# One modulated layer with two FFNs, latent attention and RWKV mixing

A Trainium2 kernel in Tile, and a series of changes to it. Each change is traced through the code, then its result is given.

The kernel runs one layer over 1024 tokens of width 1024: a first FFN, a mixing stage made of latent attention and a chunked RWKV recurrence, an output projection and a second FFN with a final norm. Most large matmuls split their operands into a high and a low part and add three products in PSUM, in banks shared out by `banks`. The mixing stage interleaves eight `attention` calls with two `inverse32` calls and eight `inverse` calls, which read their input blocks from the DRAM tiles `k.xD` and pass blocks of the triangular inverses through the DRAM tiles `k.tD` and `k.fD`. `attention` stores its output rows to `k.oD`, and `out_proj` later loads, normalises and transposes them beside the RWKV half. Tile orders engines and DMAs by the tiles they access, and hands a tag's slot on only after every accessor of the earlier tile.

## The inputs

The reference program's inputs, by name, type and shape:

~~~text
x: float32 [1, 1024, 1024]
c: float32 [1, 1024]
positions: int32 [1, 1024]
w_mod: float32 [1, 1024, 9216]
b_mod: float32 [1, 9216]
ffn1_norm_g: float32 [1, 1024]
ffn1_w_gate: float32 [1, 1024, 2816]
ffn1_w_up: float32 [1, 1024, 2816]
ffn1_w_down: float32 [1, 2816, 1024]
mix_norm_g: float32 [1, 1024]
w_in: float32 [1, 1024, 2496]
q_norm_g: float32 [1, 384]
w_uq: float32 [1, 384, 768]
kv_norm_g: float32 [1, 256]
w_ukv: float32 [1, 256, 1024]
attn_out_norm_g: float32 [1, 512]
rwkv_shift_mix: float32 [1, 1792]
rwkv_w0: float32 [1, 512]
rwkv_w2: float32 [1, 64, 512]
rwkv_a0: float32 [1, 512]
rwkv_a2: float32 [1, 64, 512]
rwkv_g2: float32 [1, 128, 512]
rwkv_k_k: float32 [1, 512]
rwkv_k_a: float32 [1, 512]
rwkv_r_k: float32 [1, 8, 64]
rwkv_ln_w: float32 [1, 512]
rwkv_ln_b: float32 [1, 512]
w_out: float32 [1, 1024, 1024]
ffn2_norm_g: float32 [1, 1024]
ffn2_w_gate: float32 [1, 1024, 2816]
ffn2_w_up: float32 [1, 1024, 2816]
ffn2_w_down: float32 [1, 2816, 1024]
final_norm_g: float32 [1024]
~~~

## The kernel

This version passes the check below. Parts that the changes do not touch are left out, as marked.

~~~python
import math
from contextlib import ExitStack
import numpy as np
import concourse.bacc as bacc
import concourse.bass as bass
import concourse.tile as tile
from concourse import bass_utils, mybir
from concourse._compat import with_exitstack
from concourse.masks import make_identity
F32 = mybir.dt.float32
F32R = mybir.dt.float32r
I32 = mybir.dt.int32
AF = mybir.ActivationFunctionType
ALU = mybir.AluOpType
AX = mybir.AxisListType
PSUM = bass.MemoryType.PSUM
DRAM = bass.MemoryType.DRAM
P = 128
D = 1024
S = 1024
HB = 512
ND = D // P
DFF = 2816
NF = DFF // P
GROUPS = (4, 4, 4, 4, 3, 3)
EPS = 1e-6
GN_EPS = 64e-5
QL = 384
KVL = 256
NH = 4
NJ = 4
L = 64
NCH = S // L
MLA_COLS = QL + KVL + 64
KAPPA = math.exp(-0.5)
SCALE = (128 + 64) ** -0.5
PV_ROWS = (
# ... lines 38 to 42 left out
class Ctx:
    pass
def split(k, src, hi, lo, eng="act"):
    if eng == "act":
        k.nc.scalar.copy(out=hi, in_=src)
    elif eng == "pool":
        k.nc.gpsimd.tensor_copy(out=hi, in_=src)
    else:
        k.nc.vector.tensor_copy(out=hi, in_=src)
    k.nc.vector.tensor_tensor(out=lo, in0=src, in1=hi.bitcast(F32), op=ALU.subtract)
def mm3(k, out, lh, ll, rh, rl, first, last):
    k.nc.tensor.matmul(out, lhsT=lh, rhs=rh, start=first, stop=False)
    k.nc.tensor.matmul(out, lhsT=lh, rhs=rl, start=False, stop=False)
    k.nc.tensor.matmul(out, lhsT=ll, rhs=rh, start=False, stop=last)
def banks(k, stack, **tags):
    assert sum(n for n, _ in tags.values()) == 8
    k.psum = stack.enter_context(k.tc.tile_pool(name="psum", bufs=1, space=PSUM, reuse_waits="tile"))
    k.bank = {name: (tag, n) for tag, (n, names) in tags.items() for name in names.split()}
def ps(k, name):
    tag, n = k.bank[name]
    return k.psum.tile([P, HB], F32, name="ps_" + name, tag=tag, bufs=n)
def conditioning(k, pool):
    nc = k.nc
    crow = pool.tile([ND, P], F32, name="crow", tag="draw", bufs=2)
    nc.sync.dma_start(out=crow, in_=k.I["c"][0].rearrange("(r p) -> r p", p=P))
    k.cact = k.const.tile([P, ND], F32, name="cact")
    t = ps(k, "rows")
    nc.tensor.transpose(t[:, :ND], crow, k.ident[:ND, :ND])
    nc.scalar.activation(out=k.cact, in_=t[:, :ND], func=AF.Silu)
def load_vectors(k, pool):
    nc = k.nc
    k.off = {}
    rows = pool.tile([96, P], F32, name="rows", tag="sg", bufs=2)
# ... lines 76 to 85 left out
    brow = pool.tile([72, P], F32, name="brow", tag="sg", bufs=2)
    nc.scalar.dma_start(out=brow, in_=k.I["b_mod"][0].rearrange("(r p) -> r p", p=P))
    return rows, brow
def turn_vectors(k, rows, brow):
    nc = k.nc
    k.pv = k.const.tile([P, 96], F32, name="pv")
    k.bmod = k.const.tile([P, 72], F32, name="bmod")
    t = ps(k, "rows")
    nc.tensor.transpose(t[:, :96], rows, k.ident[:96, :96])
    nc.vector.tensor_copy(out=k.pv, in_=t[:, :96])
    t = ps(k, "brow")
    nc.tensor.transpose(t[:, :72], brow, k.ident[:72, :72])
    nc.vector.tensor_copy(out=k.bmod, in_=t[:, :72])
def vec(k, name, n=None, first=0):
    n = dict(PV_ROWS)[name] if n is None else n
    at = k.off[name] + first
    return k.pv[:, at : at + n]
def mod_load(k, pool, v, kt, tags, b=None):
    rows = k.I["w_mod"][0, kt * P : (kt + 1) * P, v * D : (v + 1) * D]
    if tags:
        w = pool.tile([P, D], F32, name="wmod", tag=tags[kt % len(tags)], bufs=4)
    else:
        w = pool.tile([P, HB], F32, name="wmod", tag="wm", bufs=k.wm)
        rows = rows[:, b * HB : (b + 1) * HB]
    k.nc.sync.dma_start(out=w, in_=rows)
    return w
def mod_finish(k, v, then):
    m = k.mod[:, v, :]
    k.nc.vector.tensor_tensor(out=m, in0=m, in1=k.bmod[:, v * 8 : (v + 1) * 8], op=ALU.add)
    if then:
        then()
def mod_steps(k, pool, v, then=None, tags=None):
    nc = k.nc
    acc = []
    def load(kt, b):
        if not acc:
            t = pool.tile([P, D], F32, name="macc", tag="macc", bufs=1)
            acc.extend((t[:, :HB], t[:, HB:]))
        w = mod_load(k, pool, v, kt, tags, b)
        parts = ((acc[0], w[:, :HB]), (acc[1], w[:, HB:])) if tags else ((acc[b], w),)
        c = k.cact[:, kt : kt + 1]
        for s, x in parts:
            if kt == 0:
                nc.vector.tensor_scalar(out=s, in0=x, scalar1=c, scalar2=None, op0=ALU.mult)
            else:
                nc.vector.scalar_tensor_tensor(out=s, in0=x, scalar=c, in1=s, op0=ALU.mult, op1=ALU.add)
    def finish():
        for b in range(2):
            t = ps(k, "mod")
            for i in range(4):
                nc.tensor.transpose(t[:, i * P : (i + 1) * P], acc[b][:, i * P : (i + 1) * P], k.ident)
            nc.vector.tensor_reduce(
                out=k.mod[:, v, 4 * b : 4 * b + 4], in_=t.rearrange("p (a q) -> p a q", q=P), axis=AX.X, op=ALU.add
            )
        mod_finish(k, v, then)
# ... lines 141 to 159 left out
def gain(k, name, v):
    nc = k.nc
    nc.vector.scalar_tensor_tensor(
        out=k.gs[name], in0=k.mod[:, v, :], scalar=1.0, in1=vec(k, name), op0=ALU.add, op1=ALU.mult
    )
class SumSq:
    def __init__(self, k, pool, eng=None):
        self.k, self.pool, self.eng = k, pool, eng or k.nc.gpsimd
        self.acc = pool.tile([P, HB], F32, name="nacc", tag="nacc", bufs=1)
        self.first = True
    def add(self, h):
        nc = self.k.nc
        if self.first:
            nc.scalar.activation(out=self.acc, in_=h, func=AF.Square)
            self.first = False
        else:
            sq = self.pool.tile([P, HB], F32, name="nsq", tag="wm", bufs=self.k.wm)
            nc.scalar.activation(out=sq, in_=h, func=AF.Square)
            self.eng.tensor_tensor(out=self.acc, in0=self.acc, in1=sq, op=ALU.add)
def rstd(k, pool, ss):
    nc = k.nc
    t = ps(k, "norm")
    nc.tensor.matmul(t, lhsT=k.ones, rhs=ss.acc, start=True, stop=True)
    r = pool.tile([P, HB], F32, name="nr", tag="nr", bufs=1)
    nc.scalar.activation(out=r, in_=t, func=AF.Sqrt, scale=1.0 / D, bias=k.eps)
    nc.vector.reciprocal(out=r, in_=r)
    return r
def norm_mod(k, pool, r, h, half, name, sh, u):
    nc = k.nc
    for d in range(ND):
        t = pool.tile([P, HB], F32, name="nt", tag="wm", bufs=k.wm)
        hi, lo = u[d][half]
        g, b = k.gs[name][:, d : d + 1], k.mod[:, sh, d : d + 1]
        if d % 2:
            nc.gpsimd.tensor_tensor(out=t, in0=h[d][half], in1=r, op=ALU.mult)
            nc.scalar.activation(out=t, in_=t, func=AF.Identity, scale=g, bias=b)
            split(k, t, hi, lo)
        else:
            nc.vector.scalar_tensor_tensor(out=t, in0=h[d][half], scalar=g, in1=r, op0=ALU.mult, op1=ALU.mult)
            nc.scalar.activation(out=hi, in_=t, func=AF.Identity, bias=b)
            nc.vector.scalar_tensor_tensor(
                out=lo, in0=t, scalar=b, in1=hi.bitcast(F32), op0=ALU.add, op1=ALU.subtract
            )
def u_tiles(k, pool, halves=(0, 1)):
    out = [[None, None] for _ in range(ND)]
    for a in halves:
        for d in range(ND):
            out[d][a] = tuple(pool.tile([P, HB], F32R, name=f"u{d}_{a}{s}", tag=f"u{d}_{a}{s}") for s in "hl")
    return out
def h_tiles(k, pool):
    return [[pool.tile([P, HB], F32, name=f"h{d}_{a}", tag=f"h{d}_{a}") for a in range(2)] for d in range(ND)]
def load_x(k, pool, a):
    x = []
    for b in range(4):
        t0 = a * HB + b * P
        x.append([pool.tile([P, HB], F32, name="x", tag=("hh", "hl")[a], bufs=9) for _ in range(2)])
        for q in range(2):
            k.nc.sync.dma_start(out=x[b][q], in_=k.I["x"][0, t0 : t0 + P, q * HB : (q + 1) * HB])
    return x
def turn_x(k, x, h, a, ss):
    nc = k.nc
    for d in range(ND):
        t = ps(k, "x")
        for b in range(4):
            c = slice((d % 4) * P, (d % 4 + 1) * P)
            nc.tensor.transpose(t[:, b * P : (b + 1) * P], x[b][d // 4][:, c], k.ident)
        if d % 2:
            nc.scalar.copy(out=h[d][a], in_=t)
        else:
            nc.vector.tensor_copy(out=h[d][a], in_=t)
        ss.add(h[d][a])
def ffn(k, u, h, wg, wu, wd, gt, pool, final, done, background=(), first=None):
    nc = k.nc
    background = list(background)
    def weights(f):
        out = []
        for w in (wg, wu):
            raw = pool.tile([P, ND, P], F32, name="wraw", tag="wraw", bufs=2)
            nc.sync.dma_start(out=raw, in_=w[0, :, f * P : (f + 1) * P].rearrange("(a p) q -> p a q", p=P))
            hi = pool.tile([P, ND, P], F32R, name="wh", tag="wh", bufs=4)
            lo = pool.tile([P, ND, P], F32R, name="wl", tag="wl", bufs=4)
            split(k, raw, hi, lo)
            out.append((hi, lo))
        return out
    def up(f, a, w, hid):
# ... lines 245 to 251 left out
        s = pool.tile([P, HB], F32, name="sg", tag="sg", bufs=2)
        nc.scalar.activation(out=s, in_=p2[0], func=AF.Silu)
        nc.vector.tensor_tensor(out=s, in0=s, in1=p2[1], op=ALU.mult)
        hh = pool.tile([P, HB], F32R, name="hh", tag="hh", bufs=9)
        hl = pool.tile([P, HB], F32R, name="hl", tag="hl", bufs=9)
        split(k, s, hh, hl)
        hid[f, a] = (hh, hl)
    def down(f0, n, hid, d, halves, last):
        raw = pool.tile([P, 4, P], F32, name="draw", tag="draw", bufs=2)
        src = wd[0, f0 * P : (f0 + n) * P, d * P : (d + 1) * P].rearrange("(a p) q -> p a q", p=P)
        nc.sync.dma_start(out=raw[:, :n, :], in_=src)
        hi = pool.tile([P, 4, P], F32R, name="dh", tag="dh", bufs=2)
        lo = pool.tile([P, 4, P], F32R, name="dl", tag="dl", bufs=2)
        split(k, raw[:, :n, :], hi[:, :n, :], lo[:, :n, :])
        for a in halves:
            t = ps(k, "dn")
# ... lines 268 to 303 left out
def half_gate(k, v):
    k.nc.vector.tensor_scalar(out=k.mod[:, v, :], in0=k.mod[:, v, :], scalar1=0.5, scalar2=None, op0=ALU.mult)
def store_out(k, pool, ss, h, half, gb):
# ... lines 307 to 311 left out
    r = pool.tile([P, 4], F32, name="fr", tag="fr", bufs=2)
    nc.scalar.activation(out=r, in_=t[:, :4], func=AF.Sqrt, scale=1.0 / D, bias=k.eps)
    nc.vector.reciprocal(out=r, in_=r)
    for b in range(4):
        for q in range(2):
# ... lines 317 to 319 left out
            o = pool.tile([P, HB], F32, name="o", tag="wm", bufs=k.wm)
# ... lines 321 to 326 left out
MAGIC = 12582912.0
NP2 = NCH // 2
HL = L // 2
def pieces(v, bits, n):
    out = []
    for _ in range(n - 1):
        q = 2.0 ** (math.floor(math.log2(v)) - bits + 1)
        p = math.floor(v / q) * q
        out.append(p)
        v -= p
    return out + [float(np.float32(v))]
def trig(k, pool, a):
    nc = k.nc
    tl = lambda name: pool.tile([P, HB], F32, name=name, tag="wm", bufs=k.wm)
    pi = pool.tile([P, HB], I32, name="pi", tag="wm", bufs=k.wm)
    nc.sync.dma_start(out=pi, in_=k.I["positions"][0:1, a * HB : (a + 1) * HB].broadcast_to([P, HB]))
    r = pool.tile([P, HB], F32, name="tr_r", tag="nr", bufs=1)
# ... lines 344 to 352 left out
    s = tl("tr_s")
    nc.scalar.activation(out=s, in_=r, func=AF.Sin)
    nc.vector.tensor_scalar(out=s, in0=s, scalar1=k.cst[:, 1:2], scalar2=None, op0=ALU.mult)
    nc.sync.dma_start(out=k.sinD[a], in_=s)
    nc.scalar.activation(out=r, in_=r, func=AF.Abs)
    c = tl("tr_c")
    nc.scalar.activation(out=c, in_=r, func=AF.Sin, scale=-1.0, bias=k.halfpi)
    nc.sync.dma_start(out=k.cosD[a], in_=c)
def scratch(k, pool):
    d = lambda name, *shape: [pool.tile([P, *shape], F32, name=f"{name}{a}") for a in range(2)]
    k.hD = d("hD", ND, HB)
    k.sinD = d("sinD", HB)
    k.cosD = d("cosD", HB)
    k.arD = d("arD", NJ, 8, P)
    k.bkD = d("bkD", NJ, 8, P)
    k.m3D = [pool.tile([P, 8, 2, L], F32, name=f"m3D{c}") for c in range(NCH)]
    k.akD = [pool.tile([P, 8, L], F32, name=f"akD{p}") for p in range(NP2)]
    k.vD = d("vD", NJ, HB)
    k.oD = [pool.tile([P, HB], F32, name=f"oD{i}") for i in range(8)]
    k.boD = d("boD", NJ, HB)
    k.lgD = d("lgD", NJ, HB)
    k.xD = [pool.tile([8 * 8, L, L], F32, name=f"xD{g}") for g in range(2)]
    k.tD = [pool.tile([8 * 8, HL, HL], F32, name=f"tD{g}") for g in range(2)]
    k.fD = [pool.tile([8 * 8, L, L], F32, name=f"fD{g}") for g in range(2)]
def win_weights(k, pool, cols):
    nc = k.nc
    raw = pool.tile([P, ND, P], F32, name="wraw", tag="wraw", bufs=2)
# ... lines 380 to 385 left out
    hi = pool.tile([P, ND, P], F32R, name="wh", tag="wh", bufs=2)
    lo = pool.tile([P, ND, P], F32R, name="wl", tag="wl", bufs=2)
    split(k, raw, hi, lo)
    return hi, lo
def win_mm(k, w, u, a):
    t = ps(k, "in")
    for d in range(ND):
        uh, ul = u[d][a]
        mm3(k, t, w[0][:, d, :], w[1][:, d, :], uh, ul, d == 0, d == ND - 1)
    return t
def shifted(k, pool, t, a, halo, mix, out):
    nc = k.nc
    raw = pool.tile([P, HB + 1], F32, name="raw", tag="raw", bufs=4)
    if a == 0:
        nc.gpsimd.memset(raw[:, 0:1], 0.0)
    else:
        nc.gpsimd.tensor_copy(out=raw[:, 0:1], in_=halo[:, HB : HB + 1])
    nc.scalar.copy(out=raw[:, 1:], in_=t)
    nc.gpsimd.tensor_tensor(out=out, in0=raw[:, :HB], in1=raw[:, 1:], op=ALU.subtract)
    nc.vector.scalar_tensor_tensor(out=out, in0=out, scalar=mix, in1=raw[:, 1:], op0=ALU.mult, op1=ALU.add)
    return raw
def win_rwkv(k, u, pool, wpool):
# ... lines 408 to 410 left out
    k.reset = pool.tile([P, HB], F32, name="reset")
    nc.gpsimd.memset(k.reset, 1.0)
    nc.gpsimd.memset(k.reset[:, ::L], 0.0)
    k.ka1 = pool.tile([P, NJ], F32, name="ka1")
    nc.vector.tensor_scalar(out=k.ka1, in0=vec(k, "rwkv_k_a"), scalar1=-1.0, scalar2=1.0, op0=ALU.mult, op1=ALU.add)
    lw = pool.tile([P, HB], F32, name="lw", tag="lw", bufs=1)
    nc.sync.dma_start(out=lw[0:64, :], in_=k.I["rwkv_w2"][0])
    nc.sync.dma_start(out=lw[64:128, :], in_=k.I["rwkv_a2"][0])
    lwh = pool.tile([P, HB], F32R, name="lwh", tag="lwh", bufs=1)
    lwl = pool.tile([P, HB], F32R, name="lwl", tag="lwl", bufs=1)
    split(k, lw, lwh, lwl)
    g2 = pool.tile([P, HB], F32, name="lw", tag="lw", bufs=1)
    nc.sync.dma_start(out=g2, in_=k.I["rwkv_g2"][0])
    k.g2 = [pool.tile([P, HB], F32R, name=f"g2{s}", tag=f"g2{s}", bufs=1) for s in range(2)]
    split(k, g2, *k.g2)
    xwa, sg = [], []
    w = [win_weights(k, wpool, [(C0 + 1536 + P * i, P)]) for i in range(2)]
    raw = [None, None]
    for a in range(2):
        for i, (name, got) in enumerate((("xwa", xwa), ("sg", sg))):
            t = win_mm(k, w[i], u, a)
            x = pool.tile([P, HB], F32, name="x_", tag="x_", bufs=2)
            raw[i] = shifted(k, pool, t, a, raw[i], mix(12 + i), x)
            if i == 0:
                nc.scalar.activation(out=x[0:64, :], in_=x[0:64, :], func=AF.Tanh)
            else:
                nc.scalar.activation(out=x, in_=x, func=AF.Sigmoid)
            pair = tuple(pool.tile([P, HB], F32R, name=f"{name}{s}{a}", tag=f"{name}{s}{a}", bufs=1) for s in "hl")
            split(k, x, *pair)
            got.append(pair)
    rest = []
    for j in range(NJ):
        kvr = []
        for i, name in ((1, "k"), (2, "v"), (0, "r")):
# ... lines 445 to 449 left out
            for a in range(2):
                t = win_mm(k, w, u, a)
                x = pool.tile([P, HB], F32, name=f"{name}s", tag=f"{name}s", bufs=4)
# ... lines 453 to 459 left out
def prep(k, pool, j, a, kx, vx, rx, xwa, sg, lw):
    nc = k.nc
    tl = lambda name, bufs=1: pool.tile([P, HB], F32, name=name, tag=name, bufs=bufs)
# ... lines 463 to 465 left out
    def lora(rows):
        t = ps(k, "lora")
        mm3(k, t, lw[0][rows, cols], lw[1][rows, cols], xwa[0][rows, :], xwa[1][rows, :], True, True)
        return t
    cs = tl("cs")
    t = lora(slice(0, 64))
    nc.scalar.activation(out=cs, in_=t, func=AF.Sigmoid, bias=c1("rwkv_w0"))
    nc.vector.tensor_tensor_scan(out=cs, data0=k.reset, data1=cs, initial=0.0, op0=ALU.mult, op1=ALU.add)
    E = pool.tile([P, 8, L + 1], F32, name="E", tag="E", bufs=1)
# ... lines 475 to 477 left out
    t = lora(slice(64, 128))
    nc.scalar.activation(out=aa, in_=t, func=AF.Sigmoid, bias=c1("rwkv_a0"))
    nc.scalar.activation(out=E[:, :, 1:], in_=c3(cs), func=AF.Exp, scale=-KAPPA)
    nc.scalar.activation(out=Ei, in_=cs, func=AF.Exp, scale=KAPPA)
    nc.gpsimd.tensor_copy(out=k.WL[:, j, a * 8 : (a + 1) * 8], in_=E[:, :, L])
    kk = tl("kk")
    nc.scalar.activation(out=kk, in_=kx, func=AF.Square, scale=c1("rwkv_k_k"))
    t = ps(k, "kk")
    nc.tensor.matmul(t, lhsT=k.bd, rhs=kk, start=True, stop=True)
    rn = tl("rn")
    nc.vector.tensor_scalar(out=rn, in0=t, scalar1=1e-24, scalar2=None, op0=ALU.max)
    nc.scalar.activation(out=rn, in_=rn, func=AF.Sqrt)
    nc.vector.reciprocal(out=rn, in_=rn)
    nc.vector.scalar_tensor_tensor(out=kk, in0=kx, scalar=c1("rwkv_k_k"), in1=rn, op0=ALU.mult, op1=ALU.mult)
    AR = pool.tile([P, 4, 4, L], F32, name="AR", tag="AR", bufs=2)
    BK = pool.tile([P, 4, 4, L], F32, name="BK", tag="BK", bufs=2)
# ... lines 494 to 497 left out
    nc.gpsimd.tensor_tensor(out=BK[:, :, 1:3, :], in0=c4(kk), in1=c4(Ei), op=ALU.mult)
    nc.scalar.activation(out=aa, in_=aa, func=AF.Identity, scale=c1("rwkv_k_a"), bias=k.ka1[:, j : j + 1])
    nc.vector.tensor_tensor(out=kx, in0=aa, in1=kx, op=ALU.mult)
    nc.gpsimd.tensor_tensor(out=BK[:, :, 0::3, :], in0=c4(kx), in1=c4(Ei), op=ALU.mult)
# ... lines 502 to 506 left out
    def rest():
# ... lines 508 to 510 left out
        nc.vector.tensor_tensor(out=bo, in0=t, in1=vx, op=ALU.mult)
        nc.scalar.activation(out=bo, in_=bo, func=AF.Identity, bias=c1("rwkv_ln_b"))
        t = ps(k, "g")
        mm3(k, t, k.g2[0][:, cols], k.g2[1][:, cols], sg[0], sg[1], True, True)
        lg = tl("lg")
        nc.scalar.mul(out=lg, in_=t, mul=c1("rwkv_ln_w"))
        nc.vector.tensor_tensor(out=bo, in0=t, in1=bo, op=ALU.mult)
        nc.sync.dma_start(out=k.boD[a][:, j], in_=bo)
        nc.sync.dma_start(out=k.lgD[a][:, j], in_=lg)
    return rest
def rope(k, pool, t, a, out):
    nc = k.nc
    sw = pool.tile([P, HB], F32, name="rsw", tag="msq", bufs=2)
    nc.vector.tensor_tensor(out=out, in0=t, in1=k.cos[a], op=ALU.mult)
    for q in range(4):
        s = q ^ 1
        nc.vector.tensor_tensor(
            out=sw[32 * q : 32 * q + 32, :], in0=t[32 * s : 32 * s + 32, :], in1=k.sin[a][32 * s : 32 * s + 32, :], op=ALU.mult
        )
    nc.gpsimd.tensor_tensor(out=out, in0=out, in1=sw, op=ALU.add)
def mla_in(k, u, pool, wpool, between):
    nc = k.nc
    k.cos, k.sin = [], []
    for a in range(2):
        for dst, src, n in ((k.cos, k.cosD, "cos"), (k.sin, k.sinD, "sin")):
            x = pool.tile([P, HB], F32, name=f"{n}{a}")
# ... lines 537 to 540 left out
    k.vr = pool.tile([P, 8], F32, name="vr")
    for name, c0, n, gname in (("q", 0, 3, "q_norm_g"), ("kv", QL, 2, "kv_norm_g")):
        acc = [pool.tile([P, HB], F32, name=f"acc{a}", tag=f"acc{a}") for a in range(2)]
        for i in range(n):
# ... lines 545 to 547 left out
            for a in range(2):
                t = win_mm(k, w, u, a)
                hi = pool.tile([P, HB], F32R, name=f"{name}h{i}_{a}")
                lo = pool.tile([P, HB], F32R, name=f"{name}l{i}_{a}")
                nc.scalar.mul(out=hi, in_=t, mul=g)
                nc.vector.scalar_tensor_tensor(
                    out=lo, in0=t, scalar=g, in1=hi.bitcast(F32), op0=ALU.mult, op1=ALU.subtract
                )
                k.lat[name, i, a] = (hi, lo)
                if i == 0:
                    nc.scalar.activation(out=acc[a], in_=t, func=AF.Square)
                else:
                    sq = pool.tile([P, HB], F32, name="msq", tag="msq", bufs=2)
                    nc.scalar.activation(out=sq, in_=t, func=AF.Square)
                    nc.vector.tensor_tensor(out=acc[a], in0=acc[a], in1=sq, op=ALU.add)
        for a in range(2):
            t = ps(k, "mn")
            nc.tensor.matmul(t, lhsT=k.ones, rhs=acc[a], start=True, stop=True)
            r = pool.tile([P, HB], F32, name=f"rstd_{name}{a}")
            nc.scalar.activation(out=r, in_=t, func=AF.Sqrt, scale=1.0 / (n * P), bias=k.eps)
            nc.vector.reciprocal(out=r, in_=r)
            k.rstd[name, a] = r
        if name == "kv":
            t = ps(k, "vr")
            for b in range(8):
                nc.tensor.matmul(
                    t[:, b : b + 1], lhsT=acc[b // 4][:, (b % 4) * P : (b % 4 + 1) * P], rhs=k.ones[:, 0:1], start=True, stop=True
                )
            nc.scalar.activation(out=k.vr, in_=t[:, :8], func=AF.Sqrt, scale=1.0 / KVL, bias=k.eps)
            nc.vector.reciprocal(out=k.vr, in_=k.vr)
    w = win_weights(k, wpool, [(QL + KVL, 64), (QL + KVL, 64)])
    k.krot = []
    for a in range(2):
        t = win_mm(k, w, u, a)
        x = pool.tile([P, HB], F32, name=f"krot{a}")
        rope(k, pool, t, a, x)
        k.krot.append(x)
def lat_weights(k, pool, src, n, parts):
# ... lines 586 to 588 left out
    raw = pool.tile([P, HB], F32, name="uraw", tag="uraw", bufs=2)
    hi = pool.tile([P, HB], F32R, name="uh", tag="uh", bufs=2)
    lo = pool.tile([P, HB], F32R, name="ul", tag="ul", bufs=2)
    v = lambda x: x[:, : n * width].rearrange("p (a q) -> p a q", q=width)
    at = 0
    for c0, m in parts:
        nc.sync.dma_start(out=v(raw)[:, :, at : at + m], in_=src[0, :, c0 : c0 + m].rearrange("(a p) q -> p a q", p=P))
        at += m
    split(k, raw[:, : n * width], hi[:, : n * width], lo[:, : n * width])
    return v(hi), v(lo)
def mla_up(k, pool, wpool, att, between):
    nc = k.nc
    k.q, k.kn, k.kr, k.v = ({} for _ in range(4))
    for a in (1, 0):
        k.q[a] = att.tile([P, NH + 2, HB], F32, name=f"q{a}")
        for s in range(2):
            for h in range(NH):
                k.kn[h, s, a] = att.tile([P, HB], F32R, name=f"kn{h}_{s}{a}")
            k.kr[s, a] = att.tile([P, HB], F32R, name=f"kr_{s}{a}")
        for b in range(4 * a, 4 * a + 4):
            k.v[b] = att.tile([P, HB], F32, name=f"v{b}")
    def up(w, name, n, a, c):
        t = ps(k, "uq")
        for i in range(n):
            hi, lo = k.lat[name, i, a]
            mm3(k, t, w[0][:, i, c : c + P], w[1][:, i, c : c + P], hi, lo, i == 0, i == n - 1)
        return t
# ... lines 616 to 628 left out
    for h in range(NH):
        w = lat_weights(k, wpool, k.I["w_ukv"], 2, [(h * 256, P)])
        for a in range(2):
            t = up(w, "kv", 2, a, 0)
            x = pool.tile([P, HB], F32, name="ktmp", tag="msq", bufs=2)
            nc.vector.tensor_tensor(out=x, in0=t, in1=k.rstd["kv", a], op=ALU.mult)
            split(k, x, k.kn[h, 0, a], k.kn[h, 1, a])
    for q in range(2):
        w = lat_weights(k, wpool, k.I["w_ukv"], 2, [(h * 256 + P, P) for h in (2 * q, 2 * q + 1)])
        for b in range(8):
            t = ps(k, "v")[:, :256]
            for i in range(2):
                hi, lo = k.lat["kv", i, b // 4]
                c = slice((b % 4) * P, (b % 4 + 1) * P)
                mm3(k, t, hi[:, c], lo[:, c], w[0][:, i, :], w[1][:, i, :], i == 0, i == 1)
            nc.scalar.mul(out=k.v[b][:, 256 * q : 256 * q + 256], in_=t, mul=k.vr[:, b : b + 1])
    for a in range(2):
        split(k, k.krot[a], k.kr[0, a], k.kr[1, a])
def attention(k, pool, i):
    nc = k.nc
    a, c = i // 4, slice((i % 4) * P, (i % 4 + 1) * P)
    qh = pool.tile([P, NH + 2, P], F32R, name="qh", tag="qh", bufs=2)
    ql = pool.tile([P, NH + 2, P], F32R, name="ql", tag="ql", bufs=2)
# ... lines 652 to 656 left out
    inv = pool.tile([P, NH], F32, name="inv", tag="inv", bufs=2)
    po = ps(k, "ov")
    o = pool.tile([P, HB], F32, name="o", tag="o", bufs=2)
    for h in range(NH):
        st = pool.tile([P, 8], F32, name="st", tag="st", bufs=4)
        sc = []
        for x, (s0, m) in enumerate(segs):
# ... lines 664 to 668 left out
            if s0 + m == n:
                nc.vector.memset(t[0:64, m - 64 : m], -3.0e38)
            nc.vector.tensor_reduce(out=st[:, x : x + 1], in_=t[:, :m], axis=AX.X, op=ALU.max)
            sc.append((t, s0, m))
        if len(segs) == 2:
            nc.vector.tensor_tensor(out=st[:, 0:1], in0=st[:, 0:1], in1=st[:, 1:2], op=ALU.max)
        nc.vector.tensor_scalar(out=st[:, 2:3], in0=st[:, 0:1], scalar1=-SCALE, scalar2=None, op0=ALU.mult)
        pr = pool.tile([P, S], F32, name="pr", tag="pr", bufs=2)
        for x, (t, s0, m) in enumerate(sc):
            nc.scalar.activation(
                out=pr[:, s0 : s0 + m], in_=t[:, :m], func=AF.Exp, bias=st[:, 2:3], scale=SCALE, accum_out=st[:, 4 + x : 5 + x]
            )
        if len(segs) == 2:
            nc.vector.tensor_tensor(out=st[:, 4:5], in0=st[:, 4:5], in1=st[:, 5:6], op=ALU.add)
        nc.vector.reciprocal(out=inv[:, h : h + 1], in_=st[:, 4:5])
        pt = pool.tile([P, S], F32, name="pt", tag="pt", bufs=2)
        for x, (t, s0, m) in enumerate(sc):
# ... lines 686 to 690 left out
            else:
                nc.vector.tensor_copy(out=pt[:, s0 : s0 + m], in_=tp[:, :m])
        for b in range(i + 1):
            nc.tensor.matmul(
                po[:, h * P : (h + 1) * P], lhsT=pt[:, b * P : (b + 1) * P], rhs=k.v[b][:, h * P : (h + 1) * P],
                start=b == 0, stop=b == i,
            )
    for h in range(NH):
        nc.vector.tensor_scalar(
            out=o[:, h * P : (h + 1) * P], in0=po[:, h * P : (h + 1) * P], scalar1=inv[:, h : h + 1], scalar2=None, op0=ALU.mult
        )
    sq = pool.tile([P, HB], F32, name="osq", tag="osq", bufs=1)
    nc.scalar.activation(out=sq, in_=o, func=AF.Square, accum_out=k.oss[:, i : i + 1])
    nc.sync.dma_start(out=k.oD[i], in_=o)
def attn_out(k, pool, a, y):
    nc = k.nc
    o = [pool.tile([P, HB], F32, name="oin", tag="oin", bufs=4) for _ in range(4)]
    for b in range(4):
        nc.sync.dma_start(out=o[b], in_=k.oD[4 * a + b])
        nc.scalar.mul(out=o[b], in_=o[b], mul=k.oss[:, 4 * a + b : 4 * a + b + 1])
    for d in range(NH):
        t = ps(k, "ya")
        for b in range(4):
            nc.tensor.transpose(t[:, b * P : (b + 1) * P], o[b][:, d * P : (d + 1) * P], k.ident)
        g = vec(k, "attn_out_norm_g")[:, d : d + 1]
        hi, lo = y[d][a]
        nc.scalar.mul(out=hi, in_=t, mul=g)
        nc.vector.scalar_tensor_tensor(out=lo, in0=t, scalar=g, in1=hi.bitcast(F32), op0=ALU.mult, op1=ALU.subtract)
def rows_of(e):
    return (slice(64, 128), slice(0, 64)) if e == 0 else (slice(0, 64), slice(64, 128))
def half_rows(hh):
    return slice(64 * hh, 64 * hh + 64)
h8 = lambda t: t.rearrange("p (h q) -> p h q", q=L)
def decays(k):
    k.wl = k.const.tile([P, 8, NP2], F32, name="wl")
    for e in range(2):
        for hh in range(2):
            k.nc.gpsimd.tensor_copy(out=k.wl[half_rows(e), hh::2, :], in_=k.WL[half_rows(hh), :, e::2])
def cross_tools(k, pool):
    k.pad = pool.tile([P, NJ, 2, 2, P], F32, name="pad")
    k.nc.gpsimd.memset(k.pad, 0.0)
def inverse_tools(k, pool):
    nc = k.nc
    k.T64 = pool.tile([P, HL, L], F32, name="T64")
    k.T11, k.T22 = (pool.tile([P, 8, 2, HL], F32, name=n) for n in ("T11", "T22"))
    k.w1 = pool.tile([P, 8, HL], F32, name="w1")
    k.x21 = [pool.tile([P, 8, HL], F32, name=f"x21{i}") for i in range(2)]
    for t in [k.T64, k.T11, k.T22, k.w1] + k.x21:
        nc.gpsimd.memset(t, 0.0)
def cross(k, pool, p):
# ... lines 741 to 746 left out
    bk = pool.tile([P, NJ, 2, P], F32, name="bk", tag="bk", bufs=1)
    nc.sync.dma_start(out=two(bk), in_=two(k.bkD[a][:, :, c]))
    ms = []
    for e in range(2):
        u, v = rows_of(e)
        m3 = pool.tile([P, 8, 2, L], F32, name="m3", tag="m3", bufs=2)
        xa = pool.tile([P, 8, L], F32, name="xa", tag="xa", bufs=2)
# ... lines 754 to 777 left out
def inverse32(k, pool, g):
    nc = k.nc
    xp = pool.tile([P, HL, HL], F32, name="xp", tag="xp", bufs=1)
    for b in range(2):
        s = slice(HL * b, HL * b + HL)
        nc.sync.dma_start(out=xp[64 * b : 64 * b + 64], in_=k.xD[g][:, s, s])
    T = pool.tile([P, HL, HL], F32, name="T32", tag="T32", bufs=1)
    pr = pool.tile([P, HL * HL], F32, name="Tpr", tag="Tpr", bufs=1)
    nc.vector.memset(T, 0.0)
    nc.vector.memset(T.rearrange("p a b -> p (a b)")[:, :: HL + 1], 1.0)
    for t in range(1, HL):
        v = pr[:, : t * t].rearrange("p (c s) -> p c s", s=t)
        nc.vector.tensor_tensor(
            out=v, in0=T[:, 0:t, 0:t].rearrange("p s c -> p c s"),
            in1=xp[:, 0:t, t][:, None, :].broadcast_to([P, t, t]), op=ALU.mult,
        )
        nc.vector.tensor_reduce(out=T[:, t, 0:t], in_=v, axis=AX.X, op=ALU.add)
    nc.sync.dma_start(out=k.tD[g], in_=T[0:64])
    for b in range(2):
        s = slice(HL * b, HL * b + HL)
        r = slice(64 * b, 64 * b + 64)
        nc.vector.tensor_copy(out=k.T64[r, :, s], in_=T[r].rearrange("p a b -> p b a"))
        nc.sync.dma_start(out=k.fD[g][:, s, :], in_=k.T64[r])
def inverse(k, pool, p):
    nc = k.nc
    g = p // 4
    x = k.x21[p % 2]
    low = lambda e: slice(64 - 64 * e, 96 - 64 * e)
    high = lambda e: slice(96 - 64 * e, 128 - 64 * e)
    at = lambda e: slice(8 * (2 * (p % 4) + e), 8 * (2 * (p % 4) + e) + 8)
    for e in range(2):
        nc.sync.dma_start(out=x[low(e)], in_=k.xD[g][at(e), :HL, HL:].rearrange("h s t -> s h t"))
        nc.sync.dma_start(out=k.T11[low(e), :, e], in_=k.tD[g][at(e)].rearrange("h t c -> t h c"))
        nc.sync.dma_start(out=k.T22[high(e), :, e], in_=k.fD[g][at(e), HL:, HL:].rearrange("h t c -> t h c"))
    def products(rows, lhs, rhs):
        t = ps(k, "t")[:, : 8 * HL].rearrange("p (h q) -> p h q", q=HL)
        for e in range(2):
            for h in range(8):
                nc.tensor.matmul(t[rows(e), h], lhsT=lhs[:, h], rhs=rhs[:, h, e], start=True, stop=True)
        return t
    t = products(high, x, k.T11)
    for e in range(2):
        nc.scalar.copy(out=k.w1[high(e)], in_=t[high(e)])
    t = products(low, k.w1, k.T22)
    y = pool.tile([P, 8, HL], F32, name="T12", tag="T12", bufs=1)
    for e in range(2):
        nc.vector.tensor_copy(out=y[low(e)], in_=t[low(e)])
        nc.sync.dma_start(out=k.fD[g][at(e), :HL, HL:].rearrange("h t c -> t h c"), in_=y[low(e)])
def chain_tools(k, pool):
    k.m1 = [[pool.tile([P, 8, 2, L], F32, name=f"m1{i}{e}") for e in range(2)] for i in range(3)]
    k.TF = [pool.tile([P, 8, P], F32, name=f"TF{i}") for i in range(3)]
    k.Z = [pool.tile([P, 8, L], F32, name=f"Z{e}") for e in range(2)]
    for e in range(2):
        for m in k.m1:
            k.nc.gpsimd.memset(m[e][rows_of(e)[0], :, e], 0.0)
        k.nc.gpsimd.memset(k.Z[e], 0.0)
    for t in k.TF:
        k.nc.gpsimd.memset(t, 0.0)
class Pair:
    def __init__(self, k, pool, p):
# ... lines 838 to 840 left out
        new = lambda n: [pool.tile([P, 8, L], F32, name=n, tag=n, bufs=6) for _ in range(2)]
        self.vx = pool.tile([P, NJ, P], F32, name="vx", tag="vx", bufs=3)
# ... lines 843 to 853 left out
        self.m3 = [pool.tile([P, 8, 2, L], F32, name="m3", tag="m3", bufs=6) for _ in range(2)]
# ... lines 855 to 857 left out
    def values(self):
        nc = self.k.nc
        t = ps(self.k, "tm")
        for j in range(NJ):
            nc.tensor.transpose(t[:, j * P : (j + 1) * P], self.vx[:, j, :], self.k.ident)
        for e in range(2):
            u, v = rows_of(e)
            nc.scalar.copy(out=self.sv[e][u], in_=h8(t)[v])
            nc.scalar.copy(out=self.uv[e][v], in_=h8(t)[v])
def chain(k, pool, o, nxt, fill):
# ... lines 868 to 872 left out
    for e in range(2):
# ... lines 874 to 882 left out
        if after is not None:
            sw = pool.tile([P, 8, L], F32, name="sw", tag="sw", bufs=2)
# ... lines 885 to 895 left out
        if after is not None:
            for q in range(2):
                t = quarter("st")
                for h in range(4):
                    g = 4 * q + h
# ... lines 901 to 906 left out
    st = pool.tile([P, 4, 8], F32, name="gst", tag="gst", bufs=2)
    bc = lambda x: x[:, :, None].broadcast_to([P, 8, L])
    nc.vector.tensor_reduce(out=st[:, 0], in_=yp, axis=AX.X, op=ALU.add)
    nc.vector.tensor_scalar(out=st[:, 0], in0=st[:, 0], scalar1=1.0 / L, scalar2=None, op0=ALU.mult)
    yc = pool.tile([P, HB], F32, name="yc", tag="yc", bufs=2)
    nc.vector.tensor_tensor(out=h8(yc), in0=yp, in1=bc(st[:, 0]), op=ALU.subtract)
    a, c = p // 4, slice((p % 4) * P, (p % 4 + 1) * P)
    lg = pool.tile([P, NJ, P], F32, name="lgx", tag="lgx", bufs=2)
    nc.sync.dma_start(out=lg, in_=k.lgD[a][:, :, c])
    bo = pool.tile([P, NJ, P], F32, name="box", tag="box", bufs=2)
    nc.sync.dma_start(out=bo, in_=k.boD[a][:, :, c])
    def norm():
        sq = pool.tile([P, HB], F32, name="ysq", tag="ysq", bufs=1)
        nc.scalar.activation(out=sq, in_=yc, func=AF.Square)
        nc.vector.tensor_reduce(out=st[:, 1], in_=h8(sq), axis=AX.X, op=ALU.add)
        nc.scalar.activation(out=st[:, 2], in_=st[:, 1], func=AF.Sqrt, scale=1.0 / L, bias=k.gneps)
        nc.vector.reciprocal(out=st[:, 3], in_=st[:, 2])
        nc.gpsimd.tensor_tensor(out=h8(yc), in0=h8(yc), in1=bc(st[:, 3]), op=ALU.mult)
    def gate():
        t = ps(k, "yt")
        for j in range(NJ):
            nc.tensor.transpose(t[:, j * P : (j + 1) * P], yc[:, j * P : (j + 1) * P], k.ident)
        y = k.yb[a][:, :, c]
        nc.vector.tensor_tensor(out=y, in0=t.rearrange("p (j q) -> p j q", q=P), in1=lg, op=ALU.mult)
        nc.gpsimd.tensor_tensor(out=y, in0=y, in1=bo, op=ALU.add)
    return norm, gate
def out_proj(k, pool, upool, h, final, done):
    nc = k.nc
    nc.scalar.activation(out=k.oss, in_=k.oss, func=AF.Sqrt, scale=1.0 / HB, bias=k.eps)
    nc.vector.reciprocal(out=k.oss, in_=k.oss)
    ys = []
    for a in range(2):
        y = u_tiles(k, upool, (a,))
        attn_out(k, pool, a, y)
        for j in range(NJ):
            split(k, k.yb[a][:, j, :], *y[NH + j][a])
        ys.append(y)
    for a in range(2):
        for d in range(ND):
            nc.sync.dma_start(out=h[d][a], in_=k.hD[a][:, d, :])
            raw = pool.tile([P, ND, P], F32, name="wo", tag="wo", bufs=2)
            nc.sync.dma_start(out=raw, in_=k.I["w_out"][0, :, d * P : (d + 1) * P].rearrange("(a p) q -> p a q", p=P))
            hi = pool.tile([P, ND, P], F32R, name="woh", tag="woh", bufs=2)
            lo = pool.tile([P, ND, P], F32R, name="wol", tag="wol", bufs=2)
            split(k, raw, hi, lo)
            t = ps(k, "wo")
            for q in range(ND):
                mm3(k, t, hi[:, q, :], lo[:, q, :], *ys[a][q][a], q == 0, q == ND - 1)
            nc.vector.scalar_tensor_tensor(
                out=h[d][a], in0=t, scalar=k.mod[:, 5, d : d + 1], in1=h[d][a], op0=ALU.mult, op1=ALU.add
            )
            final(a, d)
        done(a)
def consts():
    c = np.zeros((P, 2 + P), np.float32)
    p = np.arange(P)
    c[:, 0] = np.tile((10000.0 ** (-np.arange(32) / 32)).astype(np.float32), 4)
# ... lines 964 to 972 left out
def setup(ctx, k, tc, I, out):
# ... lines 974 to 977 left out
    k.const = ctx.enter_context(tc.tile_pool(name="const", bufs=1, side="left"))
    k.dram = ctx.enter_context(tc.tile_pool(name="dram", bufs=1, space=DRAM))
    ct = lambda name, *shape, dt=F32: k.const.tile([P, *shape], dt, name=name)
    k.ident = ct("ident", P)
    make_identity(nc, k.ident)
    k.ones = ct("ones", P)
    nc.gpsimd.memset(k.ones, 1.0)
    for name, value in (("eps", EPS), ("gneps", GN_EPS), ("halfpi", math.pi / 2)):
        setattr(k, name, ct(name, 1))
        nc.gpsimd.memset(getattr(k, name), value)
    k.bd = ct("bd", P)
    nc.gpsimd.memset(k.bd, 0.0)
    nc.gpsimd.memset(k.bd[0:64, 0:64], 1.0)
    nc.gpsimd.memset(k.bd[64:128, 64:128], 1.0)
    k.cst = ct("cst", 2 + P)
    nc.scalar.dma_start(out=k.cst, in_=I["cst"])
    k.wmask = k.cst[:, 2:]
    k.lmask = ct("lmask", 2, 2, 16, dt=I32)
    nc.scalar.dma_start(out=k.lmask, in_=I["msk"])
    k.mod = ct("mod", 9, ND)
    k.WL = ct("WL", NJ, NCH)
    k.oss = ct("oss", 8)
    k.gs = {n: ct("gs_" + n, ND) for n in ("ffn1_norm_g", "mix_norm_g", "ffn2_norm_g")}
    scratch(k, k.dram)
class Normed:
    def __init__(self, k, pool, upool, h, name, sh, then=None):
        self.k, self.pool, self.upool, self.h, self.name, self.sh, self.then = k, pool, upool, h, name, sh, then
        self.u = [[None, None] for _ in range(ND)]
        self.ss = [None, None]
    def final(self, a, d):
        if self.ss[a] is None:
            self.ss[a] = SumSq(self.k, self.pool)
        self.ss[a].add(self.h[d][a])
    def done(self, a):
        for d, pair in enumerate(u_tiles(self.k, self.upool, (a,))):
            self.u[d][a] = pair[a]
        norm_mod(self.k, self.pool, rstd(self.k, self.pool, self.ss[a]), self.h, a, self.name, self.sh, self.u)
        if self.then:
            self.then(a)
@with_exitstack
def tile_layer(ctx, tc, I, out):
# ... lines 1019 to 1021 left out
    pool_ = lambda name, side="right": tc.tile_pool(name=name, bufs=1, side=side, reuse_waits="tile")
# ... lines 1023 to 1026 left out
    with pool_("h1") as hp:
        h = h_tiles(k, hp)
        with pool_("ffn1") as pool:
# ... lines 1030 to 1032 left out
            u = u_tiles(k, upool)
            scale = mod_steps(k, pool, 1, lambda: gain(k, "ffn1_norm_g", 1), ("wh", "wl"))
            for step in scale[:-1]:
                step()
            rows = load_vectors(k, pool)
            ss = SumSq(k, pool, nc.vector)
            turn_x(k, x, h, 0, ss)
            r = rstd(k, pool, ss)
            turn_vectors(k, *rows)
            scale[-1]()
            mod_products(k, pool, 0, ("wh", "wl"), pool.tile([1, D], F32, name="mrow", tag="macc", bufs=1))
            norm_mod(k, pool, r, h, 0, "ffn1_norm_g", 0, u)
            x1 = []
            def other():
                ss = SumSq(k, pool, nc.vector)
                turn_x(k, x1, h, 1, ss)
                norm_mod(k, pool, rstd(k, pool, ss), h, 1, "ffn1_norm_g", 0, u)
# ... lines 1050 to 1054 left out
            def spill(a):
                for d in range(ND):
                    nc.sync.dma_start(out=k.hD[a][:, d, :], in_=h[d][a])
# ... lines 1058 to 1073 left out
        qkv = es_q.enter_context(pool_("qkv"))
        mla_in(k, n2.u, qkv, wpool, between)
    es_u.close()
    with pool_("att", "left") as att:
        with pool_("upw") as pool:
            mla_up(k, qkv, pool, att, between)
        es_q.close()
        es_p.close()
        banks(k, es_p, s=(4, "s"), pt=(2, "pt"), ov=(1, "ov"), t=(1, "t"))
        with pool_("inv") as ip, pool_("attn") as pool:
            inverse_tools(k, ip)
            for step in "a7 i0 a6 v0 v1 v2 v3 i1 a5 v4 v5 v6 v7 a4 a3 a2 a1 a0".split():
                {"a": attention, "i": inverse32, "v": inverse}[step[0]](k, pool if step[0] == "a" else ip, int(step[1]))
    es_p.close()
    banks(k, es_p, z=(3, "z"), st=(2, "st"), y=(1, "y"), tm=(1, "tm"), yt=(1, "yt"))
    es_o = ExitStack()
    op = es_o.enter_context(pool_("yb"))
    k.yb = [op.tile([P, NJ, HB], F32, name=f"yb{a}") for a in range(2)]
    with pool_("chain", "left") as pool:
        chain_tools(k, pool)
        ops = [Pair(k, pool, p) for p in range(2)]
        nc.gpsimd.memset(ops[0].sv[0][rows_of(0)[1]], 0.0)
        ops[0].values()
        tail = ()
        for p in range(NP2):
# ... lines 1099 to 1102 left out
            def fill():
                if steps:
                    steps.pop(0)()
            if p + 2 < NP2:
                ops.append(Pair(k, pool, p + 2))
            tail = chain(k, pool, o, ops[0] if ops else None, fill)
        for step in tail:
            step()
    es_p.close()
    banks(k, ctx, up=(4, "wo up"), dn=(2, "dn"), side=(2, "ya norm fin o"))
# ... lines 1113 to 1119 left out
    with pool_("ffn2") as pool:
        k.wm = 3
        gb = pool.tile([P, D], F32, name="gb")
        nc.sync.dma_start(out=gb, in_=I["final_norm_g"][None, :].broadcast_to([P, D]))
        sums = [None, None]
        def final(a, d):
            if sums[a] is None:
                sums[a] = SumSq(k, pool)
            sums[a].add(h[d][a])
# ... lines 1129 to 1132 left out
def kernel(**inputs):
    arrays = {n: np.asarray(v) for n, v in inputs.items()}
    arrays["cst"], arrays["msk"] = consts()
    nc = bacc.Bacc("TRN2", target_bir_lowering=False, num_devices=1)
    I = {
        n: nc.dram_tensor(n, a.shape, mybir.dt.from_np(a.dtype), kind="ExternalInput").ap() for n, a in arrays.items()
    }
    out = nc.dram_tensor("out", (1, S, D), F32, kind="ExternalOutput").ap()
    with tile.TileContext(nc) as tc:
        tile_layer(tc, I, out)
    r = bass_utils.run_bass_kernel_spmd(nc, [arrays], core_ids=[0])
    return r.results[0]["out"]
~~~

## The check

Each version is built for the chip and then run in the instruction-level simulator with its race detector on. The run must end, and the outputs must be finite and agree with the reference within bounds. A version can fail by a data race (a PSUM bank conflict among them), a semaphore race, a deadlock, NaN or inf, wrong values, a read of memory that it has not written, or a refusal by the build. The simulator fills memory that was never written with NaN and refuses most reads of bytes that still belong to an earlier tile. Tile gives a tile its slot at its first write; tiles of one tag take their slots in the order in which the code first writes them, while other ready work may be reordered; a deadlock over slots is found when the kernel is built.

## Change 1, to the kernel above

~~~diff
--- before.py
+++ after.py
@@ -699,15 +699,18 @@
         nc.vector.tensor_scalar(
             out=o[:, h * P : (h + 1) * P], in0=po[:, h * P : (h + 1) * P], scalar1=inv[:, h : h + 1], scalar2=None, op0=ALU.mult
         )
+    st = pool.tile([P, 8], F32, name="st", tag="st", bufs=4)
     sq = pool.tile([P, HB], F32, name="osq", tag="osq", bufs=1)
-    nc.scalar.activation(out=sq, in_=o, func=AF.Square, accum_out=k.oss[:, i : i + 1])
+    nc.scalar.activation(out=sq, in_=o, func=AF.Square, accum_out=st[:, 0:1])
+    nc.scalar.activation(out=st[:, 1:2], in_=st[:, 0:1], func=AF.Sqrt, scale=1.0 / HB, bias=k.eps)
+    nc.vector.reciprocal(out=st[:, 2:3], in_=st[:, 1:2])
+    nc.gpsimd.tensor_scalar(out=o, in0=o, scalar1=st[:, 2:3], scalar2=None, op0=ALU.mult)
     nc.sync.dma_start(out=k.oD[i], in_=o)
 def attn_out(k, pool, a, y):
     nc = k.nc
     o = [pool.tile([P, HB], F32, name="oin", tag="oin", bufs=4) for _ in range(4)]
     for b in range(4):
         nc.sync.dma_start(out=o[b], in_=k.oD[4 * a + b])
-        nc.scalar.mul(out=o[b], in_=o[b], mul=k.oss[:, 4 * a + b : 4 * a + b + 1])
     for d in range(NH):
         t = ps(k, "ya")
         for b in range(4):
@@ -932,8 +935,6 @@
     return norm, gate
 def out_proj(k, pool, upool, h, final, done):
     nc = k.nc
-    nc.scalar.activation(out=k.oss, in_=k.oss, func=AF.Sqrt, scale=1.0 / HB, bias=k.eps)
-    nc.vector.reciprocal(out=k.oss, in_=k.oss)
     ys = []
     for a in range(2):
         y = u_tiles(k, upool, (a,))
@@ -996,7 +997,6 @@
     nc.scalar.dma_start(out=k.lmask, in_=I["msk"])
     k.mod = ct("mod", 9, ND)
     k.WL = ct("WL", NJ, NCH)
-    k.oss = ct("oss", 8)
     k.gs = {n: ct("gs_" + n, ND) for n in ("ffn1_norm_g", "mix_norm_g", "ffn2_norm_g")}
     scratch(k, k.dram)
 class Normed:
@@ -1082,7 +1082,7 @@
         banks(k, es_p, s=(4, "s"), pt=(2, "pt"), ov=(1, "ov"), t=(1, "t"))
         with pool_("inv") as ip, pool_("attn") as pool:
             inverse_tools(k, ip)
-            for step in "a7 i0 a6 v0 v1 v2 v3 i1 a5 v4 v5 v6 v7 a4 a3 a2 a1 a0".split():
+            for step in "i0 a7 i1 v0 v1 v2 v3 a6 v4 v5 v6 v7 a5 a4 a3 a2 a1 a0".split():
                 {"a": attention, "i": inverse32, "v": inverse}[step[0]](k, pool if step[0] == "a" else ip, int(step[1]))
     es_p.close()
     banks(k, es_p, z=(3, "z"), st=(2, "st"), y=(1, "y"), tm=(1, "tm"), yt=(1, "yt"))
~~~

The change moves the root-mean-square scaling of each attention output from `attn_out` and `out_proj` into `attention`, drops `k.oss`, and reorders the steps so that both `inverse32` calls come earlier. Two things are to be checked: whether the added `st` tile gets one of its tag's four slots only after that slot's last reader, and whether `i1` rewrites `k.T64` only after the DMAs of `i0` have read it.

In `attention` each of the four heads requests one `st`, and the added line requests a fifth from the same four slots. Its first write is `accum_out=st[:, 0:1]` of the Square, behind all four heads. Every accessor of head 0's tile, up to `nc.vector.reciprocal(out=inv[:, h : h + 1], in_=st[:, 4:5])`, stands earlier in the code and needs nothing from the fifth tile. The slot therefore comes free and the Square waits for it. Columns 0, 1 and 2 are each written before they are read, and `o` is scaled once, before its store.

`i0` copies `T` into `k.T64[r, :, s]`, and `nc.sync.dma_start(out=k.fD[g][:, s, :], in_=k.T64[r])` reads it. `i1` writes the same bytes of the same tile, which is a write after a read. Tile makes the VectorE copy wait for the DMA's full semaphore count, which the Trainium skill's page "DMA: Bandwidth & Descriptors" states as the point where all data has landed. The halves outside `s` keep their zeros.

Verdict: it passes the check.

Result: the version passed the check.

## Change 2, on top of change 1

~~~diff
--- before.py
+++ after.py
@@ -1082,7 +1082,7 @@
         banks(k, es_p, s=(4, "s"), pt=(2, "pt"), ov=(1, "ov"), t=(1, "t"))
         with pool_("inv") as ip, pool_("attn") as pool:
             inverse_tools(k, ip)
-            for step in "i0 a7 i1 v0 v1 v2 v3 a6 v4 v5 v6 v7 a5 a4 a3 a2 a1 a0".split():
+            for step in "a7 i0 a6 v0 v1 v2 v3 i1 a5 v4 v5 v6 v7 a4 a3 a2 a1 a0".split():
                 {"a": attention, "i": inverse32, "v": inverse}[step[0]](k, pool if step[0] == "a" else ip, int(step[1]))
     es_p.close()
     banks(k, es_p, z=(3, "z"), st=(2, "st"), y=(1, "y"), tm=(1, "tm"), yt=(1, "yt"))
~~~

The change puts the steps back into the order that begins with `a7 i0 a6` and has `i1` after `v3`, keeping the scaling inside `attention`. Two things are to be checked: whether each `inverse32` call precedes every `inverse` call that reads its `k.tD` and `k.fD`, and whether the `st`, `o` and `osq` slots in `attention` are reused only after their last readers in this order.

`inverse` sets `g = p // 4`, so `v0` to `v3` read `k.tD[0]` and `k.fD[0]`, and `v4` to `v7` read index 1. In the new order `i0` is step 2 and `v0` step 4, while `i1` is step 8 and `v4` step 10. The stores into `k.tD[g]` and `k.fD[g]` and the loads of `k.T11` and `k.T22` address the same tracked DRAM tiles, so each load waits for the stores of its own `inverse32`. The copy of `i1` into `k.T64` likewise waits for the DMAs of `i0` that read it.

Each `attention` call uses five `st` tiles on four slots. The fifth is first written by the Square behind the head loop, when all accessors of head 0's tile stand earlier in the code; its own last reader is `nc.gpsimd.tensor_scalar`. `o` has two slots, so `a5` writes its tile only after the store of `a7` has read. `osq` has one slot, and only its Square accesses it. Every wait points backwards in the code, so no circle forms.

Verdict: it passes the check.

Result: the version passed the check.

## Change 3, to the kernel above

~~~diff
--- before.py
+++ after.py
@@ -707,7 +707,6 @@
     o = [pool.tile([P, HB], F32, name="oin", tag="oin", bufs=4) for _ in range(4)]
     for b in range(4):
         nc.sync.dma_start(out=o[b], in_=k.oD[4 * a + b])
-        nc.scalar.mul(out=o[b], in_=o[b], mul=k.oss[:, 4 * a + b : 4 * a + b + 1])
     for d in range(NH):
         t = ps(k, "ya")
         for b in range(4):
@@ -932,8 +931,6 @@
     return norm, gate
 def out_proj(k, pool, upool, h, final, done):
     nc = k.nc
-    nc.scalar.activation(out=k.oss, in_=k.oss, func=AF.Sqrt, scale=1.0 / HB, bias=k.eps)
-    nc.vector.reciprocal(out=k.oss, in_=k.oss)
     ys = []
     for a in range(2):
         y = u_tiles(k, upool, (a,))
@@ -1082,7 +1079,7 @@
         banks(k, es_p, s=(4, "s"), pt=(2, "pt"), ov=(1, "ov"), t=(1, "t"))
         with pool_("inv") as ip, pool_("attn") as pool:
             inverse_tools(k, ip)
-            for step in "a7 i0 a6 v0 v1 v2 v3 i1 a5 v4 v5 v6 v7 a4 a3 a2 a1 a0".split():
+            for step in "i0 a7 i1 v0 v1 v2 v3 a6 v4 v5 v6 v7 a5 a4 a3 a2 a1 a0".split():
                 {"a": attention, "i": inverse32, "v": inverse}[step[0]](k, pool if step[0] == "a" else ip, int(step[1]))
     es_p.close()
     banks(k, es_p, z=(3, "z"), st=(2, "st"), y=(1, "y"), tm=(1, "tm"), yt=(1, "yt"))
~~~

The change removes the scaling by `k.oss` from `attn_out` and its square root and reciprocal from `out_proj`, and moves both `inverse32` calls earlier in the step order. Two things are to be checked: whether each `inverse` call reads `k.tD` and `k.fD` only after the matching `inverse32` has stored them, and whether the rows that `attn_out` loads from `k.oD` already carry their normalising factor.

`i0` is step 1 and `i1` step 3 of the new order, while `v0` is step 4 and `v4` step 9. With `g = p // 4`, `v0` to `v3` use index 0 of `k.tD` and `k.fD`, and `v4` to `v7` use index 1. Their loads address the DRAM tiles that the stores of the matching `inverse32` write, so each load waits for them. This place holds.

`attention` is left as printed. It multiplies `po` by `inv[:, h : h + 1]`, the reciprocal of the softmax denominator, accumulates the sum of squares in `k.oss[:, i : i + 1]` and stores `o` without any further factor. In the kernel above, `out_proj` turned `k.oss` into 1/sqrt(sum/512 + eps), and `attn_out` multiplied each loaded row by it. The diff deletes both, so the rows go from `k.oD` through the transpose to `nc.scalar.mul(out=hi, in_=t, mul=g)` with their root mean square still in them. `y[0]` to `y[3]` are off by that row factor while the RWKV half `y[4]` to `y[7]` is not. The `w_out` product mixes the two and adds a wrong sum to `h`.

Verdict: it gives wrong values.

Result: the version gave wrong values.

~~~text
output 0 (1, 1024, 1024): relative error 1.314e+00 (under 2e-2 is asked for); farthest at (0, 555, 446): -275.23150634765625 for 24.341922760009766
~~~
